# A change to a kernel

A Trainium2 kernel in raw Bass for eight cores. Each change is traced through the code before it is run; then its result is given, and at the end why.

## The inputs

From the reference program:

~~~python
D_MODEL = 1024
BATCH = 8
SEQ = 2048
DEPTH = 1
DEC_BATCH = 128
DEC_SEQ = 1
PAST_LEN = 16384
PAGE_SIZE = 128
POOL_WINDOWS = (2, 4, 8, 16)
N_POOL_GROUPS = len(POOL_WINDOWS)
POOL_WIDTH = D_MODEL // 2
POOL_GROUP = POOL_WIDTH // N_POOL_GROUPS
POOL_STATE = max(POOL_WINDOWS) - 1
GMLP_WIDTH = D_MODEL // 2
N_GMLP_GROUPS = 4
GMLP_GROUP = GMLP_WIDTH // N_GMLP_GROUPS
CHUNK = 128
D_FF = -(-8 * D_MODEL // (3 * 256)) * 256
IN_WIDTH = POOL_WIDTH + 2 * GMLP_WIDTH + 2 * D_MODEL
EPS = 1e-6
kernel_name = "pool_gmlp_gated_hybrid_step"
def setup_inputs(seed: int = 0) -> dict:
    key = jax.random.key(seed)
    ks = jax.random.split(key, 20)
    f32 = jnp.float32
    def nrm(k, shape, scale):
        return jax.random.normal(k, shape, f32) * scale
    def gain(k, shape):
        return 1.0 + 0.02 * jax.random.normal(k, shape, f32)
    return {
        "x_prompt": nrm(ks[0], (BATCH, SEQ, D_MODEL), 1.0),
        "x_sample": nrm(ks[1], (DEC_BATCH, DEC_SEQ, D_MODEL), 1.0),
        "state_pool": nrm(ks[2], (DEPTH, DEC_BATCH, POOL_STATE, POOL_WIDTH), 1.0),
        "w_in": nrm(ks[3], (DEPTH, D_MODEL, IN_WIDTH), D_MODEL ** -0.5),
        "g_mix": gain(ks[4], (DEPTH, D_MODEL)),
        "w_pool": nrm(ks[5], (DEPTH, N_POOL_GROUPS, POOL_GROUP, POOL_GROUP), POOL_GROUP ** -0.5),
        "s_pool": gain(ks[6], (DEPTH, POOL_WIDTH)),
        "w_s": nrm(ks[7], (DEPTH, N_GMLP_GROUPS, CHUNK, CHUNK), CHUNK ** -0.5),
        "b_s": gain(ks[8], (DEPTH, N_GMLP_GROUPS, CHUNK)),
        "g_v": gain(ks[9], (DEPTH, GMLP_WIDTH)),
        "w_pool_out": nrm(ks[10], (DEPTH, POOL_WIDTH, D_MODEL), POOL_WIDTH ** -0.5),
        "w_gmlp_out": nrm(ks[11], (DEPTH, GMLP_WIDTH, D_MODEL), GMLP_WIDTH ** -0.5),
        "w_out": nrm(ks[12], (DEPTH, D_MODEL, D_MODEL), D_MODEL ** -0.5),
        "g_ffn": gain(ks[13], (DEPTH, D_MODEL)),
        "w_gate": nrm(ks[14], (DEPTH, D_MODEL, D_FF), D_MODEL ** -0.5),
        "w_up": nrm(ks[15], (DEPTH, D_MODEL, D_FF), D_MODEL ** -0.5),
        "w_down": nrm(ks[16], (DEPTH, D_FF, D_MODEL), D_FF ** -0.5),
        "g_final": gain(ks[17], (D_MODEL,)),
    }
~~~

## The kernel

This version passes the check below. Parts that the changes do not touch are left out, as marked.

~~~python
import numpy as np
from contextlib import ExitStack
import concourse.bass as bass
import concourse.mybir as mybir
from concourse.bass_utils import run_bass_kernel_spmd
F32 = mybir.dt.float32
F16 = mybir.dt.float16
AF = mybir.ActivationFunctionType
ALU = mybir.AluOpType
D = 1024
DFF = 2816
NF = DFF // 128
SEQ = 2048
NSMP = 16
NCORES = 8
NT = SEQ // 128
TOK = SEQ + NSMP
EPS = 1e-6
XW = 1032
NBANK = 8
ENGS = ('sp', 'pool', 'act', 'dve', 'pe')
NFA = 10
HTOK = TOK // 2
NJ = 3
WJ = HTOK // NJ
NXS = 6
GRAN = 16
LAG = 3000.0
HSL = 1000.0
ENTER = 650.0
LAND = 750.0
C_ID = 0
C_GT = 128
C_BS = 136
C_SM = C_BS + 512
C_IC = C_SM
C_SP = C_IC + 64
C_W00 = C_SP + 4
C_B0 = C_W00 + 4
C_GVT = C_B0 + 4
C_MASK = C_GVT + 4
C_WS = C_MASK + 128
C_STB = C_WS + 512
C_WP = C_STB + 1024
C_SEL = C_WP + 512
C_GV = C_SEL + 128
C_GF = C_GV + 512
C_GN = C_GF + 1024
C_ALL = C_GN + 1024
def unit_list():
    u = []
# ... lines 52 to 55 left out
    for d in range(8):
        if d % 2 == 0:
            u.append(('go', d // 2))
        u += [('ga', d), ('gb', d)]
    u += [('wo', k) for k in range(8)]
    for f in range(NF):
        u += [('wg', f), ('wu', f), ('wd', f)]
    return u
UNITS = unit_list()
UIDX = {u: i for i, u in enumerate(UNITS)}
class PT:
    def __init__(self):
        self.bank = None
        self.ops = []
        self.lw = None
        self.rd = []
class PV:
    def __init__(self, pt, fn):
        self.pt = pt
        self.fn = fn
# ... lines 76 to 78 left out
class Rings:
    def __init__(self):
        self.t = 0.0
        self.q = [[], []]
        self.gate = [0.0, 0.0]
        self.pend = []
    def left(self, i):
        return sum(x[0] * x[1] for x in self.q[i])
    def enter(self, o):
        i = 1 if o.eng == 'pool' else 0
        if not self.q[i]:
            self.gate[i] = self.t + (LAG if self.q[1 - i] else 0.0)
        self.q[i].append([o.nbytes[0], o.nbytes[1], o])
    def add(self, t, o):
        self.pend.append((t, o.i, o))
        self.pend.sort()
    def step(self, limit):
        while True:
            while self.pend and self.pend[0][0] <= self.t:
                self.enter(self.pend.pop(0)[2])
# ... lines 99 to 136 left out
class Prog:
    def __init__(self, PS):
        self.PS = PS
        self.ops = []
        self.lw = {}
        self.rd = {}
        self.gc = {}
        self.untracked = set()
    def r(self, x):
        return x.fn(self.PS[x.pt.bank]) if isinstance(x, PV) else x
# ... lines 147 to 158 left out
        base = int(ap.offset) % dims[0][0]
# ... lines 160 to 167 left out
    def add(self, eng, fn, reads=(), writes=(), dur=100.0, lat=100.0, prio=0.0, dma=None, nbytes=0,
# ... lines 169 to 171 left out
        o.eng, o.fn, o.dur, o.lat, o.prio, o.dma, o.nbytes = eng, fn, dur, lat, prio, dma, nbytes
# ... lines 173 to 220 left out
        return o
    def schedule(self, bank_free0):
        ops = self.ops
        for o in ops:
# ... lines 225 to 239 left out
        def est(o, ready):
            t = max(free[o.eng], ready)
            if o.alloc:
                fb = [bank_free[b] for b in range(NBANK) if bank_pt[b] is None]
                if len(fb) < len(o.alloc):
                    return None
                t = max(t, sorted(fb)[len(o.alloc) - 1])
            return t
        nleft = len(ops)
        def release(o):
            for s in o.succs:
                q = ops[s]
                q.npred -= 1
                if q.npred == 0:
                    rd = 0.0
                    for p in q.preds:
                        if q.eng == 'pe' and ops[p].eng == 'pe':
                            rd = max(rd, ops[p].end)
                        else:
                            rd = max(rd, ops[p].done)
                    cand[q.eng].append((rd + q.margin, s))
# ... lines 261 to 376 left out
    def run(self, eng, e, sems):
        for o in self.order[eng]:
            for (sk, val) in o.waits:
                e.wait_ge(sems[sk], val)
            ins = o.fn(e)
            if o.dma is not None:
                ins.then_inc(sems[o.dma], 16)
            else:
                ins.then_inc(sems['E_' + eng], 1)
def nfree(ap):
    n = 1
    for (_, c) in list(ap.ap)[1:]:
        n *= int(c)
    return n
def build_nc():
    nc = bass.Bass("TRN2", target_bir_lowering=False, dynamic_dma_scratch_size=4096)
    def din(name, shape):
        return nc.dram_tensor(name, list(shape), F32, kind="ExternalInput").ap()
    def dout(name, shape):
        return nc.dram_tensor(name, list(shape), F32, kind="ExternalOutput").ap()
# ... lines 397 to 406 left out
    xd = nc.dram_tensor("xd", [SEQ, D], F32, kind="Internal").ap()
    st3 = st.rearrange("(b k) c -> b k c", k=15)
    es = ExitStack()
    with es:
        def sb(name, shape, dt):
            return es.enter_context(nc.sbuf_tensor(name, list(shape), dt))
# ... lines 413 to 417 left out
        X = sb("X", [128, NXS + 1, XW], F32)
        Fr = sb("Fr", [128, 4472], F32)
# ... lines 420 to 422 left out
        NCOL = 72
# ... lines 424 to 433 left out
        gT = idg[:, 128:136]
# ... lines 435 to 453 left out
        def mt(n):
            a = Mr[:, mo[0]:mo[0] + n]
            mo[0] += n
            return a
# ... lines 458 to 464 left out
        bs_repf = mt(256).bitcast(F16)
        bs_rep = bs_repf.rearrange("p (g i) -> p g i", g=4)
        wsb = mt(528)
        bs_row = wsb[:, 0:512]
        ones = nout[:, 384:512]
        AB = mt(1088).rearrange("p (a t) -> p a t", a=2)
# ... lines 471 to 473 left out
        mgo = M16[:, 17408:17408 + 4096].rearrange("p (g c) -> p g c", g=4)
# ... lines 475 to 478 left out
        hb = [Sx[:, 8 * HTOK + i * 1032:8 * HTOK + i * 1032 + 1024] for i in range(4)]
# ... lines 480 to 482 left out
        PS = [es.enter_context(nc.psum_tensor("ps%d" % i, [128, 512], F32)) for i in range(NBANK)]
        P = Prog(PS)
        P.untracked.add('junk')
        def mm(pt, sl, pairs, prio, start=True, stop=True, after=(), more=False):
            out = PV(pt, sl)
            n = nfree(pairs[0][1])
            rd = [x for pr in pairs for x in pr]
            def fn(e):
                ap = P.r(out)
                ins = None
                for i, (l, rr) in enumerate(pairs):
                    ins = e.matmul(out=ap, lhsT=l, rhs=rr, start=(start and i == 0),
                                   stop=(stop and i == len(pairs) - 1), skip_group_check=more)
                return ins
            f = 4.0 if pairs[0][1].dtype == F32 else 1.0
            per = max(25.0, n / 2.4 * f + 2.5)
            return P.add('pe', fn, reads=rd, writes=[out], dur=per * len(pairs), lat=140.0, prio=prio, after=after)
        def pe_multi(pt, items, prio, per, reads, nmm):
            out = PV(pt, lambda p: p[:, :])
            return P.add('pe', lambda e: items(e, PS[pt.bank]), reads=reads, writes=[out],
                         dur=per * nmm, lat=140.0, prio=prio)
        def act(out, in_, func, prio, scale=1.0, accum=None, n=None):
            reads = [in_] + ([scale] if not isinstance(scale, float) else [])
            writes = [out] + ([accum] if accum is not None else [])
            def fn(e):
                kw = {}
                if accum is not None:
                    kw['accum_out'] = accum
                return e.activation(out=P.r(out), in_=P.r(in_), func=func, scale=scale, **kw)
# ... lines 512 to 516 left out
        def vdur(n, per):
            return n * per + 65.0
        def vtt(out, a, b, op, prio, n, eng='dve', per=1.04, margin=0.0):
            return P.add(eng, lambda e: e.tensor_tensor(out=P.r(out), in0=P.r(a), in1=P.r(b), op=op),
                         reads=[a, b], writes=[out], dur=vdur(n, per), lat=145.0, prio=prio, margin=margin)
        def vhh(out, a, b, op, prio, n, margin=0.0):
            return vtt(out, a, b, op, prio, n, per=0.52, margin=margin)
        def vstt(out, a, sc, b, op0, op1, prio, n):
            rd = [a, b] + ([sc] if not isinstance(sc, float) else [])
            return P.add('dve', lambda e: e.scalar_tensor_tensor(out=P.r(out), in0=P.r(a), scalar=sc,
                                                                 in1=P.r(b), op0=op0, op1=op1),
                         reads=rd, writes=[out], dur=vdur(n, 1.04) + 65.0, lat=145.0, prio=prio)
        def vts(out, a, s1, s2, op0, op1, prio, n):
            rd = [a] + [s for s in (s1, s2) if s is not None and not isinstance(s, float)]
            return P.add('dve', lambda e: e.tensor_scalar(out=P.r(out), in0=P.r(a), scalar1=s1, scalar2=s2,
                                                          op0=op0, op1=op1),
                         reads=rd, writes=[out], dur=vdur(n, 0.6), lat=145.0, prio=prio)
        def vcopy(out, a, prio, n, eng='dve', per=0.6):
            return P.add(eng, lambda e: e.tensor_copy(out=P.r(out), in_=P.r(a)),
                         reads=[a], writes=[out], dur=vdur(n, per), lat=145.0, prio=prio)
        def memset(eng, ap, val, prio=-5.0):
            return P.add(eng, lambda e: e.memset(ap, val), writes=[ap], dur=vdur(nfree(ap), 1.04),
                         lat=145.0, prio=prio)
        def rows(n, b):
            return (max(1.0, n / 16.0), 45.0 + b * 0.04)
        def dma(q, out, in_, sem, nbytes, prio, after=(), tr=False):
            def fn(e):
                if tr:
                    return e.dma_start_transpose(out=out, in_=in_)
                return e.dma_start(out=out, in_=in_)
            return P.add(q, fn, reads=[in_], writes=[out],
                         dur=(570.0 if q == 'pool' else 450.0), lat=0.0, prio=prio, dma=sem, nbytes=nbytes,
                         after=after, margin=(300.0 if q == 'pool' else 0.0))
        where = {}
        def load(u, ap, sem, prio, after=()):
            where[u] = ap
            o_ = dma('pool', ap, wpk[UIDX[u], :, :], sem, rows(128, 4096), prio, after)
            o_.slack = HSL if prio < 0.35 else 0.0
            return o_
        def U(u):
            return where[u]
# ... lines 558 to 560 left out
        def xtile(t):
            return xt_of[t]
        x_dma = {}
        def xload(t, prio, after=()):
            s_ = xtile(t)
            if t < NT:
                o_ = dma('sp', slots[s_][:, 0:D], xp[t * 128:(t + 1) * 128, :], 'x%d' % s_, rows(128, 4096), prio, after)
            else:
                o_ = dma('sp', slots[s_][:NSMP, 0:D], xs[:, :], 'x%d' % s_, rows(16, 4096), prio, after)
            x_dma[t] = o_
        on = memset('dve', ones[0:1, :], 1.0, -9.0)
        xload(0, -10.0)
        dma('act', idg[:, :], cst[:, C_ID:C_ID + 136], 'c0', rows(128, 544), -9.9)
        dma('act', bs_row[0:1, :], cst[0:1, C_BS:C_BS + 512], 'c4', rows(1, 2048), -9.8)
        for t in range(1, NXS):
            xload(t, -10.0 + 0.1 * t)
        wd_ = {}
        for g in range(4):
            wd_[('a', g)] = load(('a', g), Sx[:, g * 1024:(g + 1) * 1024], 'w%d' % g, 0.1 + 0.01 * g)
        for k in range(4):
            wd_[('v', k)] = load(('v', k), Sx[:, 4 * HTOK + k * 1024:4 * HTOK + (k + 1) * 1024], 'w%d' % (4 + k),
                                 0.2 + 0.01 * k)
        for g in range(4):
            wd_[('u', g)] = load(('u', g), spare[:, g, :], 'w%d' % (8 + g), 0.3 + 0.01 * g)
        def cload(dst, c0, n, sem, prio, after, R=128):
            dma('sp', dst, cst[:R, c0:c0 + n], sem, rows(R, 4 * n), prio, after=[after])
        cload(cg, C_SM, 720, 'c3', -9.64, wd_[('a', 2)])
        cload(gv[:NSMP, :], C_GV, 512, 'c2', -9.61, wd_[('u', 2)], NSMP)
        cload(sgf, C_STB, 1664, 'c10', -1.2, wd_[('u', 3)])
        for g in range(4):
            wd_[('po', g)] = load(('po', g), mgo[:, g, :], 'w%d' % (12 + g), 0.4 + 0.01 * g, after=[wd_[('u', 1)]])
        zm = memset('dve', Pr[:, 0, 1408:2048], 0.0, -6.0)
        memset('dve', mhalf[:, :], -0.5)
# ... lines 594 to 597 left out
        vcopy(ident_b[:, :], ident_f, -5, 128)
        act(samT[0:1, 0:8], mhalf[0:1, 0:1].to_broadcast([1, 8]), AF.Square, -9.0, n=8)
        def spread(row, dst, n, prio, after=()):
            for c in range(0, n, 512):
                pt = PT()
                mm(pt, lambda p: p[:, :], [(ones[0:1, :], row[0:1, c:c + 512])], prio, after=after)
                vcopy(dst[:, c:c + 512], PV(pt, lambda p: p[:, :]), prio, 512, per=1.04)
        col = [0]
        def newcol():
            col[0] += 1
            return (col[0] % (NCOL // 4)) * 4
        def rstd(src, R, inv, prio):
            k = newcol()
            n = nfree(src)
            act(junk[:R, 0:n], src, AF.Square, prio, scale=inv, accum=ss[:R, k:k + 1], n=n)
            P.add('pool', lambda e: e.tensor_tensor(out=rs[:R, k:k + 1], in0=ss[:R, k:k + 1],
                                                    in1=mhalf[:R, 0:1], op=ALU.pow),
                  reads=[ss[:R, k:k + 1], mhalf[:R, :]], writes=[rs[:R, k:k + 1]],
                  dur=(560.0 if prio < 100.0 else 850.0), lat=(200.0 if prio < 100.0 else 300.0), prio=-6.0)
            return rs[:R, k:k + 1]
        hbn = [0]
        sca = lambda t: False
        def norm(t, grep, prio, xbar):
            R = 128 if t < NT else NSMP
            xt = slots[xtile(t)]
            r = rstd(xt[:R, 0:D + 1], R, 1.0 / 32.0, prio)
            hi = hbn[0] % len(hb)
            hbn[0] += 1
            if grep is None:
                if sca(t):
                    act(hb[hi][:R, :], xt[:R, 0:D], AF.Copy, prio, scale=r, n=D)
                else:
                    vts(hb[hi][:R, :], xt[:R, 0:D], r, None, ALU.mult, ALU.bypass, prio, D)
            elif grep.dtype == F16:
                act(hb[hi][:R, :], xt[:R, 0:D], AF.Copy, prio, scale=r, n=D)
                vhh(hb[hi][:R, :], hb[hi][:R, :], grep[:R, :], ALU.mult, prio, D)
            dst = hT[:, :, t * 128:t * 128 + R]
            if xbar:
                return dma('sp', dst, hb[hi][:R, :], 't%d' % hi, (64.0, 24.0) if R == 128 else (8.0, 24.0), prio, tr=True)
            pt = PT()
            def trf(e, ps):
                pb = ps[:, :].bitcast(F16).rearrange("p (k t) -> p k t", k=8)
                ins = None
                for kc in range(8):
                    ins = e.transpose(out=pb[:, kc, :R], in_=hb[hi][:R, kc * 128:(kc + 1) * 128],
                                      identity=ident_b[:R, :R])
                return ins
            pe_multi(pt, trf, prio, 57.0 if R == 128 else 25.0, [hb[hi][:R, :], ident_b[:R, :R]], 8)
            src = PV(pt, lambda p: p[:, :].bitcast(F16).rearrange("p (k t) -> p k t", k=8)[:, :, :R])
            if grep is None:
                return vtt(dst, src, gT.rearrange("p (k o) -> p k o", o=1).to_broadcast([128, 8, R]), ALU.mult, prio, 8 * R)
            return act(dst, src, AF.Copy, prio, n=8 * R)
        fv = [0]
        fu = [0]
        gelus = []
        sigs = []
        def table(func, done):
            o_ = act(tmp16[0:1, 0:8], mhalf[0:1, 0:1].to_broadcast([1, 8]), func, -8.0, n=8)
            o_.dur = 1400.0
            o_.preds = sorted(set(o_.preds) | set(q.i for q in done))
            return o_
        def follow(o_, pre):
            o_.preds = sorted(set(o_.preds) | {pre.i})
            return o_
        def a_stage(b, g, segs, prio):
            ai = g % 2
            for (c0, W) in segs:
                pt = PT()
                mm(pt, lambda p, W=W: p[:, :W],
                   [(U(('a', g))[:, k * 128:(k + 1) * 128], hT[:, k, c0:c0 + W]) for k in range(8)], prio)
                lo = 32 + c0 - b * 512
                act(AB[:, ai, lo:lo + W], PV(pt, lambda p, W=W: p[:, :W]), AF.Copy, prio)
        npp_pt = PT()
        def chain(b, g, prio):
            ai = g % 2
            w = 2 ** (g + 1)
            A = AB[:, ai, :]
            L = 512
            dst = pooled[:, g, b * L:(b + 1) * L]
            if g == 0:
                vtt(dst, A[:, 31:31 + L], A[:, 32:32 + L], ALU.subtract, prio, L)
                if b == 0:
                    P.add('dve', lambda e: e.memset(pooled[:, 0, 0:1], 0.0), writes=[pooled[:, 0, 0:1]],
                          dur=70.0, lat=145.0, prio=prio)
            else:
                n = L + w
                d0, d1 = A[:, 32 - w:32 + L], A[:, 32 - 2 * w:32 + L - w]
                W = wsb[:, 16 - w:16 + L]
                P.add('dve', lambda e: e.tensor_tensor_scan(out=W, data0=d0, data1=d1, initial=0.0,
                                                            op0=ALU.add, op1=ALU.subtract),
                      reads=[d0, d1], writes=[W], dur=vdur(n, 2.08), lat=145.0, prio=prio)
                vstt(dst, A[:, 32:32 + L], float(-w), wsb[:, 16:16 + L], ALU.mult, ALU.add, prio, L)
                if b == 0:
                    vtt(tmp16[:, :], wsb[:, 16:32], invcnt[:, g, :], ALU.mult, prio, 16)
                    vstt(pooled[:, g, 0:16], A[:, 32:48], float(-w), tmp16[:, :], ALU.mult, ALU.add, prio, 16)
            if b < 3:
                vcopy(halo[:, g, :], A[:, 16 + L:32 + L], prio, 16)
            else:
                def tr(e, ps):
                    return e.transpose(out=ps[:15, g * 128:(g + 1) * 128], in_=A[:, L + 17:L + 32],
                                       identity=ident_f)
                pe_multi(npp_pt, tr, prio, 230.0, [A[:, L + 17:L + 32], ident_f], 1)
        def chain_sample(g, prio):
            w = 2 ** (g + 1)
            pt = PT()
            mm(pt, lambda p: p[:, 0:NSMP],
               [(stb[:120, i, g * 128:(g + 1) * 128], sel[:120, i, g, :]) for i in range(2)], prio)
            vstt(pooled[:, g, SEQ:TOK], aTs[:, g, :], float(1 - w), PV(pt, lambda p: p[:, 0:NSMP]),
                 ALU.mult, ALU.add, prio, 16)
        def v_tile(t, prio):
            R = 128 if t < NT else NSMP
# ... lines 709 to 727 left out
        def u_sample(prio):
# ... lines 729 to 731 left out
            def um(e, p):
                ins = None
                for g in range(4):
                    for k in range(8):
                        ins = e.matmul(out=p[:, g * 16:(g + 1) * 16], lhsT=uw[g][:, k * 128:(k + 1) * 128], rhs=rh[k],
                                       start=(k == 0), stop=(k == 7))
                return ins
# ... lines 739 to 743 left out
            def trs(e, p):
                ins = None
                for g in range(4):
                    ins = e.transpose(out=p[:, :].bitcast(F16)[:, g * 16:(g + 1) * 16],
                                      in_=vtok[:NSMP, 8, g * 128:(g + 1) * 128], identity=ident_b[:NSMP, :NSMP])
                return ins
            pe_multi(ps, trs, prio, 60.0, [vtok[:NSMP, 8, :], ident_b[:NSMP, :NSMP]], 4)
            s4 = stmp.rearrange("p (g t) -> p g t", g=4)
            bc = lambda c: c.rearrange("p (g o) -> p g o", o=1).to_broadcast([128, 4, 16])
            vtt(s4, PV(ps, lambda p: p[:, :].bitcast(F16)[:, 0:64].rearrange("p (g t) -> p g t", g=4)), bc(w00rep),
                ALU.mult, prio, 64)
            vtt(s4, s4, bc(b0rep), ALU.add, prio, 64)
            vtt(sgT[:, :, SEQ:TOK], s4, fs.rearrange("p (g t) -> p g t", g=4), ALU.mult, prio, 64)
        def a_sample(prio):
            pt = PT()
            rh = [hT[:, k, SEQ:TOK] for k in range(8)]
            aw = [U(('a', g)) for g in range(4)]
            def am(e, p):
                ins = None
                for g in range(4):
                    for k in range(8):
                        ins = e.matmul(out=p[:, g * 16:(g + 1) * 16], lhsT=aw[g][:, k * 128:(k + 1) * 128], rhs=rh[k],
                                       start=(k == 0), stop=(k == 7))
                return ins
            pe_multi(pt, am, prio, 50.0, rh + aw, 32)
            act(aTs[:, :, :], PV(pt, lambda p: p[:, 0:64].rearrange("p (g t) -> p g t", g=4)), AF.Copy, prio, n=64)
        def u_stage(b, g, prio):
# ... lines 771 to 778 left out
            tl = [(4 * b + j) % 8 for j in range(4)]
            def spat(e, p):
                ins = None
                for j, tv in enumerate(tl):
                    ins = e.matmul(out=p[:, j * 128:(j + 1) * 128],
                                   lhsT=vtok[:, tv, g * 128:(g + 1) * 128], rhs=wsT[:, g, :],
                                   start=True, stop=True)
                return ins
            pe_multi(ps, spat, prio, 57.0, [vtok[:, tv, g * 128:(g + 1) * 128] for tv in tl] + [wsT[:, g, :]], 4)
            sv = PV(ps, lambda p: p[:, :].rearrange("p (j i) -> p j i", j=4))
            vstt(sv, sv, gvT[:, g:g + 1], bs_rep[:, g:g + 1, :].to_broadcast([128, 4, 128]), ALU.mult, ALU.add,
                 prio, 512)
            vtt(sgT[:, g, c0:c0 + W], Fb[:, fi, :W], PV(ps, lambda p: p[:, :]), ALU.mult, prio, 512)
        def xl(t):
            xload(t, -10.0 + 0.1 * t)
        for t in range(4):
            norm(t, None, -4.0 + 0.1 * t, False)
            xl(t + NXS)
        xl(NT)
        for g in range(4):
            vtt(wsT[:, g, :], ws_raw[:, g, :], mask, ALU.mult, 8.0, 128, margin=6000.0)
        spread(bs_row, bs_repf, 512, 21.0, [wd_[('a', 3)]])
        for b in range(4):
            base = 100.0 * b
            if b > 0:
                for t in range(4 * b, 4 * b + 4):
                    norm(t, None, base - 85.0 + 0.1 * (t % 4), False)
                    if t + NXS < NT:
                        xl(t + NXS)
            if b == 1:
                norm(NT, None, base + 15.0, False)
                for g in range(4):
                    vts(wpTb[:, g, :], wp_raw[:, g, :], spT[:, g:g + 1], None, ALU.mult, ALU.bypass, base + 50.0, 128)
                for g in range(4):
                    for h in range(2):
                        pt = PT()
                        mm(pt, lambda p: p[:, :], [(wpTb[:, g, :], U(('po', g))[:, h * 512:(h + 1) * 512])], base + 58.0)
                        act(Wp[:, g, h * 512:(h + 1) * 512], PV(pt, lambda p: p[:, :]), AF.Copy, base + 58.0,
                            scale=1.0 / 2 ** (g + 1))
                a_sample(base + 55.0)
            for g in range(4):
                ai = g % 2
                w = 2 ** (g + 1)
                if w < 16:
                    memset('dve', AB[:, ai, 32 - 2 * w:32 - w], 0.0, base + 9.0)
                vcopy(AB[:, ai, 32 - w:32], halo[:, g, 16 - w:16], base + 9.0, 16)
                segs = [[(0, 128), (128, 128), (256, 256)], [(512, 256), (768, 256)], [(1024, 512)], [(1536, 512)]][b]
                a_stage(b, g, segs, base + (10.0 if b < 3 else 20.0) + g)
# ... lines 827 to 829 left out
            if b == 3:
                act(nout[:15, :], PV(npp_pt, lambda p: p[:15, :]), AF.Copy, base + 40.0)
                dma('sp', npp[:, :], nout[:15, :], 'q1', rows(16, 2048), 900)
            if b == 2:
                pt = PT()
                def atr(e, p):
                    ins = None
                    for g in range(4):
                        ins = e.transpose(out=p[:NSMP, g * 128:(g + 1) * 128], in_=aTs[:, g, :],
                                          identity=ident_f)
                    return ins
                pe_multi(pt, atr, base + 28.0, 230.0, [aTs[:, :, :], ident_f], 4)
                act(nout[:NSMP, :], PV(pt, lambda p: p[:NSMP, :]), AF.Copy, base + 28.0)
                dma('sp', nps[:, 14, :], nout[:NSMP, :], 'q2', rows(16, 2048), 900)
            for t in range(4 * b, 4 * b + 4):
                v_tile(t, base + (20.0 if b < 3 else 10.0) + 0.1 * (t % 4))
# ... lines 846 to 851 left out
        def blk(j):
            return slice(WJ * j, WJ * (j + 1)), slice(HTOK + WJ * j, HTOK + WJ * (j + 1))
        def ssum(j, prio, margin=0.0):
            c1, c2 = blk(j)
            A11, A12, A21, A22 = hT[:, 0:4, c1], hT[:, 4:8, c1], hT[:, 0:4, c2], hT[:, 4:8, c2]
            S1, S2, S4 = [Sj[j][:, q, :, :] for q in range(3)]
            vhh(S1, A21, A22, ALU.add, prio, 4 * WJ, margin)
            vhh(S2, S1, A11, ALU.subtract, prio, 4 * WJ)
            vhh(A21, A11, A21, ALU.subtract, prio, 4 * WJ)
            vhh(S4, A12, S2, ALU.subtract, prio, 4 * WJ)
        def a_ops(j):
            c1, c2 = blk(j)
            return {'A11': [hT[:, k, c1] for k in range(4)], 'A12': [hT[:, k, c1] for k in range(4, 8)],
                    'A22': [hT[:, k, c2] for k in range(4, 8)], 'S1': [Sj[j][:, 0, k, :] for k in range(4)],
                    'S2': [Sj[j][:, 1, k, :] for k in range(4)], 'S3': [hT[:, k, c2] for k in range(4)],
                    'S4': [Sj[j][:, 2, k, :] for k in range(4)]}
        def ring_load(u0, u1, s, prio, after=(), tprio=None):
            load(u0, Rg[:, s, 0:1024], 'r%da' % s, prio, after)
            ld = load(u1, Rg[:, s, 1024:2048], 'r%db' % s, prio, after)
            r = Rg[:, s, :]
            B11, B21, B12, B22 = r[:, 0:512], r[:, 512:1024], r[:, 1024:1536], r[:, 1536:2048]
            T1, T2, T4 = r[:, 2048:2560], r[:, 2560:3072], r[:, 3072:3584]
            prio = tprio or prio
            vhh(T1, B12, B11, ALU.subtract, prio, 512, 3000.0)
            vhh(T2, B22, T1, ALU.subtract, prio, 512)
            vhh(B12, B22, B12, ALU.subtract, prio, 512)
            vhh(T4, B21, T2, ALU.subtract, prio, 512)
            sp = lambda a: [a[:, k * 128:(k + 1) * 128] for k in range(4)]
            return {'B11': sp(B11), 'B21': sp(B21), 'B22': sp(B22), 'T1': sp(T1), 'T2': sp(T2), 'T3': sp(B12), 'T4': sp(T4), 'ld': ld}
        tails = [[], []]
        def product(A, B, tm, sl, prio, hook):
            b1, b3, b4 = PT(), PT(), PT()
            v1, v3, v4 = PV(b1, sl), PV(b3, sl), PV(b4, sl)
            def pr(a, b):
                return [(x, y) if tm else (y, x) for x, y in zip(A[a], B[b])]
            p1 = mm(b1, sl, pr('A11', 'B11'), prio, after=tails[-2])
            hook('P1', v1)
            p5 = mm(b3, sl, pr('S1', 'T1'), prio, after=[p1])
            mm(b1, sl, pr('S2', 'T2'), prio - 0.3, start=False, more=True)
            hook('U2', v1)
            p2 = mm(b4, sl, pr('A12', 'B21'), prio, after=[p1])
            hook('C11', v4)
            mm(b1, sl, pr('S3', 'T3'), prio - 0.3, start=False, more=True)
            hook('U3', v1)
            hook('C22', v3)
            p4 = mm(b1, sl, pr('A22', 'T4'), prio - 0.3, start=False, more=True)
            hook('C21', v1)
            p3 = mm(b3, sl, pr('S4', 'B22'), prio - 0.2, start=False, more=True)
            hook('C12', v3)
            tails.append([p3, p4])
# ... lines 902 to 905 left out
        def gate_unit(d, j, B, pr):
            c1, c2 = blk(j)
            ub = un[0] % 2
            un[0] += 1
            t1, t2, t3 = tb[3 * ub:3 * ub + 3]
            h = hp[4 * ub:4 * ub + 4]
            def hook(w, v):
                if w == 'P1':
                    act(t1, v, AF.Copy, pr, n=WJ)
                elif w == 'U2':
                    act(t2, v, AF.Copy, pr, n=WJ)
                elif w == 'U3':
                    act(t3, v, AF.Copy, pr, n=WJ)
                elif w == 'C21':
                    sigs.append(follow(act(h[2], v, AF.Sigmoid, pr, n=WJ), sig0))
                else:
                    t, s = {'C11': (t1, h[0]), 'C12': (t2, h[1]), 'C22': (t3, h[3])}[w]
                    vtt(t, t, v, ALU.add, pr, WJ)
                    sigs.append(follow(act(s, t, AF.Sigmoid, pr, n=WJ), sig0))
            dep = product(a_ops(j), B, False, full, pr, hook)
            dl = d % 2
            for i, c in enumerate((c1, c2)):
                pP, pQ = PT(), PT()
                mm(pP, full, [(Wp[:, g, d * 128:(d + 1) * 128], pooled[:, g, c]) for g in range(4)], pr + 0.4, after=dep)
                vtt(h[2 * i], h[2 * i], PV(pP, full), ALU.mult, pr, WJ)
                mm(pQ, full, [(U(('go', d // 2))[:, k * 256 + dl * 128:k * 256 + dl * 128 + 128], sgT[:, k, c])
                              for k in range(4)], pr + 0.4, after=dep)
                vtt(h[2 * i + 1], h[2 * i + 1], PV(pQ, full), ALU.mult, pr, WJ)
                vhh(merged[:, d, c], h[2 * i], h[2 * i + 1], ALU.add, pr, WJ)
        Gl = []
        for g in range(4):
            Gl.append(load(('go', g), mgo[:, g, :], 'w%d' % (12 + g), 990.0 + g))
        Bd = {}
        for j in range(NJ):
            ssum(j, 995.0 + j)
        dma('sp', nps[:, 0:14, :], st3[:, 1:15, :], 'q0', rows(16, 28672), 999.0, after=[Gl[3]])
        for d in range(3):
            Bd[d] = ring_load(('ga', d), ('gb', d), d, 0.6 + 0.01 * d, [wd_[('po', 3)]], 996.0 + d)
        for j in range(NJ):
            for d in range(3):
                gate_unit(d, j, Bd[d], 1000.0 + 3 * j + d)
        for k in range(4):
            load(('wo', k), spare[:, k, :], 'w%d' % (8 + k), 1900.0 + k)
        load(('wo', 4), mgo[:, 0, :], 'w12', 1901.0)
        for d in range(3, 8):
            Bd[d] = ring_load(('ga', d), ('gb', d), d % 3, 1000.0 + 10 * d)
            for j in range(NJ):
                gate_unit(d, j, Bd[d], 1000.0 + 10 * d + j)
            if d % 2 == 1:
                wo7 = load(('wo', 4 + d // 2), mgo[:, d // 2, :], 'w%d' % (12 + d // 2), 1900.0 + d)
        ringn = [8]
        def ffn_load(f, prio):
            s = f % 3
            return ring_load(('wg', f), ('wu', f), s, prio)
        dma('pool', gffn, cst[:, C_GF:C_GF + 1024], 'c5', rows(128, 4096), 1900, after=[x_dma[NT - 1]])
        def sample_mm(steps, nst, rd, prio):
            pt = PT()
            def f(e, p):
                ins = None
                for dd in range(8):
                    ls = steps(dd)
                    for i, (l, r) in enumerate(ls):
                        ins = e.matmul(out=p[:, dd * 16:(dd + 1) * 16], lhsT=l, rhs=r,
                                       start=(i == 0), stop=(i == len(ls) - 1))
                return ins
            pe_multi(pt, f, prio, 40.0, rd, 8 * nst)
            return PV(pt, lambda p: p[:, 0:128])
        def sample_back(src, prio):
            for h in range(2):
                pt = PT()
                def f(e, p, h=h):
                    ins = None
                    for q in range(4):
                        dd = 4 * h + q
                        ins = e.transpose(out=p[:NSMP, q * 128:(q + 1) * 128], in_=src[:, dd * 16:(dd + 1) * 16],
                                          identity=ident_f)
                    return ins
                pe_multi(pt, f, prio, 230.0, [src, ident_f], 4)
                xv = X[:NSMP, NXS, h * 512:(h + 1) * 512]
                vtt(xv, xv, PV(pt, lambda p: p[:NSMP, :]), ALU.add, prio, 512)
        stored = {}
        wo_order = [0, 8, 1, 9, 2, 10, NT, 3, 11, 4, 12, 5, 13, 6, 14, 7, 15]
        for i, t in enumerate([0, 8, 1, 9, 2, 10]):
            xt_of[t] = i
        for i, t in enumerate([3, 11, 4, 12, 5, 13, 6, 14, 7, 15]):
            xt_of[t] = NXS + 1 + i
        def xstore(t, prio, o_):
            stored[t] = dma('sp', xd[t * 128:(t + 1) * 128, :], slots[xtile(t)][:, 0:D], 'x%d' % xtile(t), rows(128, 4096), prio,
                            after=[o_])
        for n_, t in enumerate(wo_order):
            pr = 2000.0 + 10.0 * n_
            if t < NT:
                xload(t, 1950.0 + n_, [wo7] if n_ > 6 else ())
                xv_ = slots[xtile(t)]
                if xtile(t) > NXS:
                    memset('dve', xv_[:, D:D + 1], 32.0 * EPS ** 0.5, pr)
                for h in range(2):
                    pt = PT()
                    pairs = [(merged[:, k, t * 128:(t + 1) * 128], U(('wo', k))[:, h * 512:(h + 1) * 512])
                             for k in range(8)]
                    if n_ < 4:
                        mm(pt, lambda p: p[:, :], pairs[:7], 2000.0 + n_, stop=False)
                        mm(pt, lambda p: p[:, :], pairs[7:], pr, start=False)
                    else:
                        mm(pt, lambda p: p[:, :], pairs, pr)
                    xv = xv_[:, h * 512:(h + 1) * 512]
                    vtt(xv, xv, PV(pt, lambda p: p[:, :]), ALU.add, pr, 512)
            else:
                wo_l = [U(('wo', k)) for k in range(8)]
                mg = [merged[:, k, SEQ:TOK] for k in range(8)]
                pv = sample_mm(lambda dd: [(wo_l[k][:, dd * 128:(dd + 1) * 128], mg[k]) for k in range(8)], 8,
                               wo_l + mg, pr)
                act(samT[:, :], pv, AF.Copy, pr, n=128)
                sample_back(samT[:, :], pr)
            tlast = norm(t, gffn, pr + 1.0, t < NT)
            if t < NT and 6 < n_ < 10:
                xstore(t, pr + 100.0, tlast)
        for n_, t in enumerate(wo_order):
            if 10 <= n_ < 12:
                xstore(t, 2200.0 + n_, tlast)
        sil0 = table(AF.Silu, sigs)
        def ffn_unit(row, j, B, pr):
# ... lines 1028 to 1032 left out
            def hook(w, v):
# ... lines 1034 to 1039 left out
                elif w == 'C11':
                    vtt(t1, t1, v, ALU.add, pr, WJ)
                    follow(act(h[0], t1, AF.Silu, pr, n=WJ), sil0)
                elif w == 'C22':
                    vtt(h[3], t3, v, ALU.add, pr, WJ)
                elif w == 'C21':
                    follow(act(h[2], v, AF.Silu, pr, n=WJ), sil0)
                    vhh(Pr[:, row, c2], h[2], h[3], ALU.mult, pr, WJ)
                else:
                    vtt(h[1], t2, v, ALU.add, pr, WJ)
                    vhh(Pr[:, row, c1], h[0], h[1], ALU.mult, pr, WJ)
            product(a_ops(j), B, False, full, pr, hook)
        def wd_load(nf, fr, prio, lds):
            hh = nf // 2
            T = [M16[:, nf * 1024 + q * hh * 512:nf * 1024 + (q + 1) * hh * 512].rearrange("p (i c) -> p i c", i=hh)
                 for q in range(3)]
            raw = [M16[:, r * 1024:(r + 1) * 1024] for r in range(nf)]
            B = {n: [] for n in ('B11', 'B21', 'B22', 'T1', 'T2', 'T3', 'T4')}
            for i in range(hh):
                after = [lds[min(i // 2, 2)]]
                load(('wd', fr[i]), raw[i], 'd%d' % i, prio + 0.01 * i, after)
                load(('wd', fr[i + hh]), raw[i + hh], 'd%d' % (i + hh), prio + 0.01 * i, after)
                B11, B12 = raw[i][:, 0:512], raw[i][:, 512:1024]
                B21, B22 = raw[i + hh][:, 0:512], raw[i + hh][:, 512:1024]
                T1, T2, T4 = [T[q][:, i, :] for q in range(3)]
                vhh(T1, B12, B11, ALU.subtract, prio + 0.5, 512, 6000.0)
                vhh(T2, B22, T1, ALU.subtract, prio + 0.5, 512, 6000.0)
                vhh(B12, B22, B12, ALU.subtract, prio + 0.5, 512)
                vhh(T4, B21, T2, ALU.subtract, prio + 0.5, 512, 6000.0)
                for n, a in (('B11', B11), ('B21', B21), ('B22', B22), ('T1', T1), ('T2', T2), ('T3', B12), ('T4', T4)):
                    B[n].append(a)
            return raw, B
        def down_sample(nf, raw, first, prio):
            hh = nf // 2
            sm, ng = sneg[:, 0, 0:hh, :], sneg[:, 1, 0:hh, :]
            a1, a2 = Pr[:, 0:hh, SEQ:TOK], Pr[:, hh:nf, SEQ:TOK]
            vhh(sm, a1, a2, ALU.add, prio, 96)
            vts(ng, a1, -1.0, None, ALU.mult, ALU.bypass, prio, 96)
            def steps(dd):
                c = slice(dd * 128, (dd + 1) * 128)
                if dd < 4:
                    return [(raw[r][:, c], Pr[:, r, SEQ:TOK]) for r in range(nf)]
                return [(raw[i + hh][:, c], sm[:, i, :]) for i in range(hh)] + [(raw[i][:, c], ng[:, i, :]) for i in range(hh)]
            pv = sample_mm(steps, nf, raw + [sm, ng, a1, a2], prio)
            if first:
                act(samT[:, :], pv, AF.Copy, prio, n=128)
            else:
                vtt(samT[:, :], samT[:, :], pv, ALU.add, prio, 128)
        keep = [[0, 8, 1, 9, 2, 10], []]
        freed = []
        def down_pair(nf, t, B, sbuf, prio, last, hold):
# ... lines 1091 to 1093 left out
            s1, s2, s4 = sbuf
            vhh(s1, A21, A22, ALU.add, prio - 5.0, hh * 128)
            vhh(s2, s1, A11, ALU.subtract, prio - 5.0, hh * 128)
            vhh(A21, A11, A21, ALU.subtract, prio - 5.0, hh * 128)
            vhh(s4, A12, s2, ALU.subtract, prio - 5.0, hh * 128)
            sp = lambda a: [a[:, i, :] for i in range(hh)]
            A = {'A11': sp(A11), 'A12': sp(A12), 'A22': sp(A22), 'S1': sp(s1), 'S2': sp(s2), 'S3': sp(A21), 'S4': sp(s4)}
            for tt in (t, t + 8):
                if tt in keep[0]:
                    keep[0].remove(tt)
                else:
                    s_ = xt_of[tt] = (NXS + 11 + tt // 8) if not last and t == 3 else freed.pop(0)
                    x_dma[tt] = dma('sp', slots[s_][:, 0:D], xd[tt * 128:(tt + 1) * 128, :], 'x%d' % s_, rows(128, 4096),
                                    prio - 6.0, after=[stored[tt]])
            xa, xb = slots[xt_of[t]], slots[xt_of[t + 8]]
            lo, hi = slice(0, 512), slice(512, 1024)
            dst = {'P1': xa[:, lo], 'U2': xa[:, hi], 'C11': xa[:, lo], 'U3': xb[:, hi], 'C22': xb[:, hi],
                   'C21': xb[:, lo], 'C12': xa[:, hi]}
            def hook(w, v):
                x_ = dst[w]
                o_ = vtt(x_, x_, v, ALU.add, prio, 512)
                if last and w in ('C22', 'C12') and t == pair_orders[1][-1]:
                    for q in late[2 * (w == 'C12'):]:
                        q.preds = sorted(set(q.preds + [o_.i]))
            product(A, B, True, lambda p: p[:, :], prio, hook)
            for tt in (t + 8, t):
                xv = slots[xt_of[tt]]
# ... lines 1121 to 1124 left out
                else:
                    stored[tt] = dma('sp', xd[tt * 128:(tt + 1) * 128, :], xv[:, 0:D], 'x%d' % xt_of[tt], rows(128, 4096), prio + 1.0)
                if not hold and xt_of[tt] <= NXS:
                    freed.append(xt_of[tt])
        late = []
        def final_norm(t, pr, split=False, two=False):
            R = 128 if t < NT else NSMP
            xv = slots[xtile(t)][:R, :]
            dstd = yp[t * 128:(t + 1) * 128, :] if t < NT else ys[:, :]
            if not split:
                r = rstd(xv[:, 0:D + 1], R, 1.0 / 32.0, pr)
                for h in range(2 if two else 1):
                    c = slice(512 * h, 512 * h + 512) if two else slice(0, D)
                    o_ = vstt(xv[:, c], xv[:, c], r, gfin[:R, c], ALU.mult, ALU.mult, pr, nfree(xv[:, c]))
                    if two:
                        late.append(o_)
                dma('sp', dstd, xv[:, 0:D], 'o%d' % xtile(t), rows(128, 4096), pr)
                return
            ks = [newcol(), newcol()]
            for h, c in enumerate((slice(0, 512), slice(512, D + 1))):
                n = c.stop - c.start
                act(junk[:R, 0:n], xv[:, c], AF.Square, pr, scale=1.0 / 32.0, accum=ss[:R, ks[h]:ks[h] + 1], n=n)
            k0, k1 = ks
            vtt(ss[:R, k1:k1 + 1], ss[:R, k0:k0 + 1], ss[:R, k1:k1 + 1], ALU.add, -6.0, 1)
            P.add('pool', lambda e: e.tensor_tensor(out=rs[:R, k1:k1 + 1], in0=ss[:R, k1:k1 + 1],
                                                    in1=mhalf[:R, 0:1], op=ALU.pow),
                  reads=[ss[:R, k1:k1 + 1], mhalf[:R, :]], writes=[rs[:R, k1:k1 + 1]],
                  dur=560.0, lat=150.0, prio=-6.0)
            for h in range(2):
                c = slice(512 * h, 512 * h + 512)
                vstt(xv[:, c], xv[:, c], rs[:R, k1:k1 + 1], gfin[:R, c], ALU.mult, ALU.mult, pr, 512)
                dma('sp' if h == 0 else 'act', dstd[:, c], xv[:, c], 'o%d' % (30 + 2 * (t // 8) + h), rows(128, 2048), pr)
        base = 3000.0
        groups = [(0, NFA), (NFA, NF - NFA)]
        pair_orders = [[0, 1, 2, 3, 4, 5, 6, 7], [7, 6, 5, 4, 3, 2, 1, 0]]
        for gi, (f0, nf) in enumerate(groups):
# ... lines 1161 to 1165 left out
            Bf = {}
            n_ = 0
            wd = None
            for part in parts:
                bm = part is parts[-1] or (gi == 0 and part is parts[0])
                seqn = [(f, j) for j in ((2, 1, 0) if gi == 1 else range(NJ)) for f in part] if bm else [(f, j) for f in part for j in range(NJ)]
                if bm:
                    for f in part:
                        Bf[f] = ffn_load(f, base + 3 * n_)
                for (f, j) in seqn:
                    if gi == 0 and n_ < 9 and f == part[0]:
                        ssum(j, 2990.0 + j, 3500.0)
                    if f not in Bf:
                        Bf[f] = ffn_load(f, base + n_)
                        if gi == 0 and f == 3:
                            for i_ in range(12, 17):
                                xstore(wo_order[i_], 2990.0 + i_, Bf[f]['ld'])
                    ffn_unit(row(f), j, Bf[f], base + n_)
                    n_ += 1
                    if n_ == (19 if gi == 0 else 16):
                        raw, B = wd_load(nf, fr, base + 40.0, [Bf[f_]['ld'] for f_ in ((4, 5, 6) if gi == 0 else (13, 14, 15))])
            base += 100.0
            hh = nf // 2
            if gi == 0:
                fa = M16[:, 17920:17920 + 1920].rearrange("p (q i c) -> p q i c", q=3, i=5)
                fb_ = Fr[:, 3440:3440 + 960].bitcast(F16).rearrange("p (q i c) -> p q i c", q=3, i=5)
                sbufs = [[b_[:, q, :, :] for q in range(3)] for b_ in (fa, fb_)]
            else:
                sbufs = [[hT[:, 0:6, c_:c_ + 128] for c_ in cs] for cs in ((2 * WJ, 2 * WJ + 128, HTOK + 2 * WJ), (WJ, WJ + 128, HTOK + WJ))]
                dma('sp', gfin, cst[:, C_GN:C_GN + 1024], 'c6', rows(128, 4096), base - 60.0)
            if last:
                keep[0] = keep[1]
            for n_, t in enumerate(pair_orders[gi]):
                down_pair(nf, t, B, sbufs[n_ % 2], base + 10.0 * n_, last, gi == 0 and n_ >= 5)
                if n_ == 5:
                    down_sample(nf, raw, not last, base + 10.0 * n_ + 5.0)
                    if last:
                        sample_back(samT[:, :], base + 10.0 * n_ + 6.0)
                        final_norm(NT, base + 10.0 * n_ + 7.0)
            base += 100.0
        P.schedule([0.0] * 7 + [50000.0])
        z = Pr[:, 0, 1408:2048]
        pe = []
        t_ = 2000.0
        warm = []
        for o_ in P.order['pe']:
            if o_.start < 45000.0:
                gap = o_.start - t_
                n_ = int((gap - 700.0) / (430.0 if t_ < 6000.0 else 235.0)) if gap > 700.0 else 0
                if n_ > 0:
                    w_ = Op()
                    w_.loose = False
                    w_.i = len(P.ops)
                    P.ops.append(w_)
                    def wf(e, n_=n_):
                        ins = None
                        for _ in range(n_):
                            ins = e.matmul(out=PS[7][:, :], lhsT=z[:, 512:640], rhs=z[:, 0:512], start=True, stop=True)
                        return ins
                    w_.eng, w_.fn, w_.preds, w_.alloc, w_.dma = 'pe', wf, [zm.i], [], None
                    w_.start, w_.done, w_.pts = t_, t_, []
                    warm.append((o_, w_))
                    pe.append(w_)
            pe.append(o_)
            t_ = o_.end
        P.order['pe'] = pe
        before = {o_.i: w_ for (o_, w_) in warm}
        gl = []
        for o_ in P.glob:
            if o_.i in before:
                gl.append(before[o_.i])
            gl.append(o_)
        P.glob = gl
        P.resolve()
        keys = ['E_' + e for e in ('pool', 'act', 'dve', 'pe')] + sorted(P.cnt.keys())
        sems = {}
        for key in keys:
            sems[key] = es.enter_context(nc.semaphore(key))
        with nc.Block() as block:
            @block.sync
            def _(e):
                P.run('sp', e, sems)
                for key in sorted(P.cnt):
                    if key[0] in 'oq':
                        e.wait_ge(sems[key], P.cnt[key])
            @block.gpsimd
            def _(e):
                P.run('pool', e, sems)
            @block.scalar
            def _(e):
                P.run('act', e, sems)
            @block.vector
            def _(e):
                P.run('dve', e, sems)
            @block.tensor
            def _(e):
                P.run('pe', e, sems)
    build_nc.prog = P
    return nc
def _tables():
# ... lines 1266 to 1269 left out
    for g in range(4):
        w = 2 ** (g + 1)
        for t in range(16):
            invcnt[:, g, t] = w / min(w, t + 1)
        for bl in range(8):
            for k in range(15):
# ... lines 1276 to 1279 left out
def _pack(w_in, w_po, w_go, w_out, w_gate, w_up, w_down):
    wpk = np.empty((len(UNITS), 128, 1024), dtype=np.float32)
    wi = w_in.reshape(8, 128, 3584)
    kcol = lambda w, c0: w[:, :, c0:c0 + 128].transpose(1, 0, 2).reshape(128, 1024)
# ... lines 1284 to 1309 left out
_NC_CACHE = {}
# ... lines 1311 to 1325 left out
    base = np.zeros((128, C_ALL), dtype=np.float32)
# ... lines 1327 to 1360 left out
~~~

## The check

Each version is built for the chip and then run in the instruction-level simulator with its race detector on. The run must end, and the outputs must be finite and agree with the reference within bounds. A version can fail by a data race, a semaphore race, a deadlock, NaN or inf, wrong values, a read of memory that it has not written, or a refusal by the build. The simulator fills memory that was never written with NaN and refuses most reads of bytes that still belong to an earlier tile.

## Change 1, to the kernel above

~~~diff
--- before.py
+++ after.py
@@ -27,6 +27,9 @@
 GRAN = 16
 LAG = 3000.0
 HSL = 1000.0
+BK7 = 22000.0
+WDM = 10000.0
+XB = 16
 ENTER = 650.0
 LAND = 750.0
 C_ID = 0
@@ -621,7 +624,7 @@
             R = 128 if t < NT else NSMP
             xt = slots[xtile(t)]
             r = rstd(xt[:R, 0:D + 1], R, 1.0 / 32.0, prio)
-            hi = hbn[0] % len(hb)
+            hi = hbn[0] % (len(hb) if grep is None else 4)
             hbn[0] += 1
             if grep is None:
                 if sca(t):
@@ -633,7 +636,10 @@
                 vhh(hb[hi][:R, :], hb[hi][:R, :], grep[:R, :], ALU.mult, prio, D)
             dst = hT[:, :, t * 128:t * 128 + R]
             if xbar:
-                return dma('sp', dst, hb[hi][:R, :], 't%d' % hi, (64.0, 24.0) if R == 128 else (8.0, 24.0), prio, tr=True)
+                o_ = dma('sp', dst, hb[hi][:R, :], 't%d' % hi, (64.0, 24.0) if R == 128 else (8.0, 24.0), prio, tr=True)
+                if grep is None:
+                    vtt(dst, dst, gT.rearrange("p (k o) -> p k o", o=1).to_broadcast([128, 8, R]), ALU.mult, prio, 8 * R)
+                return o_
             pt = PT()
             def trf(e, ps):
                 pb = ps[:, :].bitcast(F16).rearrange("p (k t) -> p k t", k=8)
@@ -797,12 +803,12 @@
         xl(NT)
         for g in range(4):
             vtt(wsT[:, g, :], ws_raw[:, g, :], mask, ALU.mult, 8.0, 128, margin=6000.0)
-        spread(bs_row, bs_repf, 512, 21.0, [wd_[('a', 3)]])
+        spread(bs_row, bs_repf, 512, -8.0)
         for b in range(4):
             base = 100.0 * b
             if b > 0:
                 for t in range(4 * b, 4 * b + 4):
-                    norm(t, None, base - 85.0 + 0.1 * (t % 4), False)
+                    norm(t, None, base - 85.0 + 0.1 * (t % 4), t >= XB)
                     if t + NXS < NT:
                         xl(t + NXS)
             if b == 1:
@@ -947,12 +953,13 @@
         for k in range(4):
             load(('wo', k), spare[:, k, :], 'w%d' % (8 + k), 1900.0 + k)
         load(('wo', 4), mgo[:, 0, :], 'w12', 1901.0)
+        wo7 = load(('wo', 7), Fr[:, 3952:3952 + 512].bitcast(F16), 'w15', 1903.5)
         for d in range(3, 8):
             Bd[d] = ring_load(('ga', d), ('gb', d), d % 3, 1000.0 + 10 * d)
             for j in range(NJ):
                 gate_unit(d, j, Bd[d], 1000.0 + 10 * d + j)
-            if d % 2 == 1:
-                wo7 = load(('wo', 4 + d // 2), mgo[:, d // 2, :], 'w%d' % (12 + d // 2), 1900.0 + d)
+            if d in (3, 5):
+                load(('wo', 4 + d // 2), mgo[:, d // 2, :], 'w%d' % (12 + d // 2), 1900.0 + d)
         ringn = [8]
         def ffn_load(f, prio):
             s = f % 3
@@ -1003,7 +1010,7 @@
                     pt = PT()
                     pairs = [(merged[:, k, t * 128:(t + 1) * 128], U(('wo', k))[:, h * 512:(h + 1) * 512])
                              for k in range(8)]
-                    if n_ < 4:
+                    if n_ < 0:
                         mm(pt, lambda p: p[:, :], pairs[:7], 2000.0 + n_, stop=False)
                         mm(pt, lambda p: p[:, :], pairs[7:], pr, start=False)
                     else:
@@ -1062,10 +1069,10 @@
                 B11, B12 = raw[i][:, 0:512], raw[i][:, 512:1024]
                 B21, B22 = raw[i + hh][:, 0:512], raw[i + hh][:, 512:1024]
                 T1, T2, T4 = [T[q][:, i, :] for q in range(3)]
-                vhh(T1, B12, B11, ALU.subtract, prio + 0.5, 512, 6000.0)
-                vhh(T2, B22, T1, ALU.subtract, prio + 0.5, 512, 6000.0)
+                vhh(T1, B12, B11, ALU.subtract, prio + 0.5, 512, WDM)
+                vhh(T2, B22, T1, ALU.subtract, prio + 0.5, 512, WDM)
                 vhh(B12, B22, B12, ALU.subtract, prio + 0.5, 512)
-                vhh(T4, B21, T2, ALU.subtract, prio + 0.5, 512, 6000.0)
+                vhh(T4, B21, T2, ALU.subtract, prio + 0.5, 512, WDM)
                 for n, a in (('B11', B11), ('B21', B21), ('B22', B22), ('T1', T1), ('T2', T2), ('T3', B12), ('T4', T4)):
                     B[n].append(a)
             return raw, B
@@ -1203,13 +1210,13 @@
                         sample_back(samT[:, :], base + 10.0 * n_ + 6.0)
                         final_norm(NT, base + 10.0 * n_ + 7.0)
             base += 100.0
-        P.schedule([0.0] * 7 + [50000.0])
+        P.schedule([0.0] * 7 + [BK7])
         z = Pr[:, 0, 1408:2048]
         pe = []
         t_ = 2000.0
         warm = []
         for o_ in P.order['pe']:
-            if o_.start < 45000.0:
+            if o_.start < min(BK7 - 1000.0, 45000.0):
                 gap = o_.start - t_
                 n_ = int((gap - 700.0) / (430.0 if t_ < 6000.0 else 235.0)) if gap > 700.0 else 0
                 if n_ > 0:
~~~

### Trace

1. The diff, hunk by hunk.
 - Constants `BK7 = 22000.0`, `WDM = 10000.0` and `XB = 16` are added.
 - In `norm`, the `hb` index becomes `hbn[0] % (len(hb) if grep is None else 4)`.
 - The `xbar` branch of `norm` gains an in-place multiply of `dst` in `hT` by `gT` when `grep is None`.
 - `spread(bs_row, bs_repf, ...)` goes from priority 21.0 to -8.0 and loses its `after`.
 - The `norm` calls of blocks 1 to 3 pass `t >= XB` as `xbar`.
 - `('wo', 7)` loads into `Fr[:, 3952:4464]` viewed as F16, on semaphore `w15`, before the loop over d = 3..7; inside the loop only d = 3 and 5 still load.
 - The split of the `wo` product changes from `n_ < 4` to `n_ < 0`.
 - Three margins in `wd_load` become `WDM`.
 - Bank 7's first free time becomes `BK7`, and the warm-up limit becomes `min(BK7 - 1000.0, 45000.0)` = 21000.

2. Index of `hb`. The printed list is `for i in range(4)`, so both moduli give 4 unless lines 480 to 482 extend it. If they do, the `gffn` norms use only buffers 0 to 3 with semaphores `t0` to `t3`. All accesses to `hb` pass through `P.add` as reads and writes. This closes.

3. Does the new transpose path run? In the blocks b = 1..3, t runs 4..15 and `t >= 16` is false on every trip. The first four calls pass False, and so does `norm(NT, ...)`. The call with `gffn` has `grep` set, so the added `vtt` is skipped there too. The new multiply is never emitted, and the number of transposing DMAs is unchanged.

4. Can the earlier `spread` read something unwritten? It multiplies `ones[0:1, :]`, written by `memset('dve', ones[0:1, :], 1.0, -9.0)`, by `bs_row[0:1, 0:512]`, written by the DMA on `c4`. `mm` lists both in `reads`, so both waits come from the access tracking. The removed `after` named `wd_[('a', 3)]`, whose destination is `Sx`; nothing in `spread` reads `Sx`. That edge carried no data.

5. Does moving it early break an overlay? `bs_row` is `wsb[:, 0:512]`, which the scan in `chain` overwrites later; `ones` lies in `nout[:, 384:512]`, which is overwritten at b = 2 and 3. The call keeps its place in program order, before both, so the later writers still take a write-after-read edge. Only the scheduling priority moves. The destination `bs_repf` has 512 F16 elements, the same as before, read by `u_stage` afterwards. The PSUM source is read by VectorE, which is legal. Nothing is lost here.

6. The `wo` destinations. `('wo', 0..3)` go to `spare`, and `('wo', 4)` to `mgo[:, 0, :]`. At d = 3, `4 + 3 // 2` = 5 goes to `mgo[:, 1, :]`; at d = 5, 6 goes to `mgo[:, 2, :]`; at d = 7 there is no load now. Index 7 is loaded once, into `Fr`. `where` therefore holds all eight before `U(('wo', k))` is first called. `mgo[:, 1, :]` holds `('go', 1)`, used by d = 2 and 3, and the load follows d = 3 in program order, so it waits for those reads.

7. Is the new operand legal? 512 F32 columns viewed as F16 give 1024 elements, the width of `wpk[UIDX[u], :, :]`. `Fr` has 4472 columns and 4464 is inside. The load is issued from `pool` and casts F32 to F16, and the Trainium skill says casting DMAs belong to GpSimd. The F16 matmul slices of 512 columns match the other `wo` tiles.

8. Does anything write `Fr[:, 3952:4464]` between the wo7 load and the last `wo` read? This is the serious question, since a tracked overwrite would be ordered yet destroy the weights. Gate units d = 3..7 use `tb` (six buffers) and `hp` (eight), defined in lines left out. With WJ = 2064/2/3 = 344, six F32 buffers take 2064 columns and eight F16 buffers take 1376, in all 3440. The down phase places `fb_` at `Fr[:, 3440:4400]`, consistent with the temporaries ending at 3440, but the definitions are not shown.

9. Could `gffn` be there? It is loaded later in program order, at priority 1900, and used until the end of the `wo` phase. It takes the F16 branch of `norm`, so its 1024 F16 elements are 512 columns; 3440 + 512 = 3952, where wo7 starts. Its placement is left out, so no overwrite is shown and none is excluded. `fb_` overlaps wo7, but its first write is in `down_pair`, after every `wo` read in program order, so the tracker adds write-after-read edges. Earlier users of `Fr`, such as `Fb`, precede the load likewise.

10. Is `w15` shared unsafely? Its users were `('po', 3)`, `('go', 3)` and `('wo', 7)` before, and they remain these three in this order. Formerly wo7 also waited for the d = 7 reads of `mgo[:, 3, :]`; now it can follow `('go', 3)` more closely. Could a wait for 32 be met by the third transfer's partial increments? That depends on the ordering of two transfers on one semaphore in `add` and `resolve`, which are left out. Printed uses such as `x%d`, with successive loads and stores on one slot, show the semaphore names are meant to be reused, but do not settle it.

11. The x loads with `after=[wo7]`. wo7 may now finish earlier, so these may be released earlier. Their destinations, slots 7 to 16, still carry tracked edges against former readers and writers. The untracked party is the warm-up, which reads `z` in `Pr`; its reads lie before 21000 in planned time, earlier than formerly. The x loads sit at priority 1957 and later. No printed line lets them precede those matmuls.

12. Bank 7. Warm matmuls write `PS[7]` and are inserted only before a PE instruction with `o_.start < 21000`. Real tiles may get bank 7 from 22000. So every warm matmul precedes every real bank 7 matmul on PE, and the skill states matmuls start and complete in program order. A reader of bank 7 waits for the real matmul's completion, hence after all warm writes. Had the old 45000 limit stayed there would be a collision; the `min` closes it.

13. The split `n_ < 0` never holds, so each half is one eight-step group with `start` and `stop` at its ends. All eight weights are in `reads`. The margins only shift planned times; semaphore waits still carry the order.

14. Weighing. Everything outside `Fr` closes by printed lines. The riskiest access is wo7 in `Fr[:, 3952:4464]`; the sizes 3440 and 512 fit a free strip, and tracked ordering covers `fb_`. A wrong overlay could give finite wrong values, and a w15 fault would give a semaphore race; neither is shown. The forecast is a pass.

Verdict before the run: it passes the check (chance of passing: 80 in 100).

### Result

The version failed with a semaphore race.

~~~text
SemaphoreRace: Pool (I-360) increments semaphore 155:w15 from 32 to 48 and is not ordered after SP (I-91)'s wait for it >= 32, which can be met by Pool (I-358) (incremented it to 32) and also by this update: on hardware the wait may pass after either.
~~~

## Trying a fix

The transfers on `w15` are `('po', 3)`, `('go', 3)` and `('wo', 7)`, ending at 16, 32 and 48. The only printed SP instruction that needs 32 is the `q0` transfer with `after=[Gl[3]]`, so I-91 is its wait, I-358 is `('go', 3)` and I-360 is `('wo', 7)`. Before the change `('wo', 7)` overwrote `mgo[:, 3, :]`, so it waited for matmuls that had themselves waited for `('go', 3)`. The new destination in `Fr` removes that edge: nothing orders I-360 after the SP wait or after I-358's increments. Step 10 saw the closer spacing but left it open. A repair can supply such an order or a separate count. A separate semaphore keeps the early load, while an added wait would hold Pool; the other `wo` loads still overwrite tiles whose readers waited.

~~~diff
--- before.py
+++ after.py
@@ -954,5 +954,5 @@
             load(('wo', k), spare[:, k, :], 'w%d' % (8 + k), 1900.0 + k)
         load(('wo', 4), mgo[:, 0, :], 'w12', 1901.0)
-        wo7 = load(('wo', 7), Fr[:, 3952:3952 + 512].bitcast(F16), 'w15', 1903.5)
+        wo7 = load(('wo', 7), Fr[:, 3952:3952 + 512].bitcast(F16), 'w16', 1903.5)
         for d in range(3, 8):
             Bd[d] = ring_load(('ga', d), ('gb', d), d % 3, 1000.0 + 10 * d)
~~~

`w15` now ends at 32, so no later increment can meet the SP wait. `w16` has one transfer, and its readers wait for 16. The semaphore list is built from `P.cnt`, so the new name is allocated there; one more should fit in 256, as `w15` is number 155 and few names sort after it. What remains is the strip `Fr[:, 3952:4464]`, whose neighbours are left out, and any second fault hidden by this one. A pass is likely. Chance of passing: 87 in 100.

The patched version passed the check.

The pass confirms that taking `('wo', 7)` off `w15` removes the race, and shows no second fault behind it; the patched version was not run on a chip. The patch cures the fault and adds no order. It keeps the early load into `Fr` and costs one semaphore. The message itself gives the semaphore `w15`, the counts 32 and 48 and the missing order. The try also states as settled which transfers I-358, I-360 and I-91 are, but the numbering and the scheduled order come from left-out lines, so those names are read from the printed order of the loads and from `after=[Gl[3]]`. No other printed load needs the same mend.

## Why change 1 failed

The rule is that `w15` may receive its third transfer only if that transfer is ordered after the increments of its second, or after the wait for the second. The Trainium skill gives the reason (DMA: two DMAs in flight on one semaphore): the engines add 1 each, so early increments of the third can stand in for missing ones of the second. Before the change, the PE reads of `mgo[:, 3, :]` at d = 6 and 7 kept the two apart.

On a chip the early pass is possible (not run). The `q0` copy reads `st3`, not the weights, so that wait seems only to pace traffic. A PE wait for `('go', 3)` on the same count would risk stale weights; whether timing allows it is unclear.

The trace in hindsight. Step 10 reached the right place and asked the right question: "Could a wait for 32 be met by the third transfer's partial increments?" It then left the question to `add` and `resolve`, and cited `x%d` reuse, which it admitted settles nothing, without checking what orders that reuse.

Printed code was enough to go on. The new load has no `after`, and searching for uses of `Gl` gives a concrete waiter at 32. The `x%d` loads and stores touch the same slot, so data edges separate them; the comparison did not carry over.

Step 14 then ranked `Fr` as the riskiest point and said a w15 fault was not shown. Its sentence "Everything outside `Fr` closes by printed lines" was false, since step 10 had left w15 open. The `Fr` overlay held in the check: the patched version keeps that destination and changes only the semaphore. The recounted sizes, 344, 3440 and 3952, stand.

To carry over. When a DMA load moves to a new destination but keeps its semaphore, check which old write-after-read edge kept it behind the previous transfer on that semaphore, and list every waiter on the earlier count, including pacing-only `after` edges.
